# A change to a kernel

A Trainium2 kernel in raw Bass for eight cores. Each change is traced through the code before it is run; then its result is given, and at the end why.

## The reference

~~~python
import math
import jax, jax.numpy as jnp
from jax import lax
import numpy as np
D_MODEL = 1024
BATCH = 4
SEQ = 4096
DEPTH = 2
D_MIX = D_MODEL
N_MIXERS = 4
D_GROUP = D_MIX // N_MIXERS
HEADS_PER_MIXER = 4
HEAD_DIM = D_GROUP // HEADS_PER_MIXER
CHUNK = 128
CONF_KERNEL = 31
POOL_WINDOWS = (2, 4, 8, 16)
SHORT_KERNEL = 3
N_EXPERTS = 16
N_EXPERT_GROUPS = 4
EXPERTS_PER_GROUP = N_EXPERTS // N_EXPERT_GROUPS
TOP_K = 2
D_EXPERT = 512
D_IN_GMLP = 2 * D_GROUP
D_IN_CONF = 2 * D_GROUP
D_IN_POOL = D_GROUP
D_IN_SCONV = 3 * D_GROUP
D_IN = D_IN_GMLP + D_IN_CONF + D_IN_POOL + D_IN_SCONV
ALPHA = (2 * DEPTH) ** 0.25
BETA = (8 * DEPTH) ** -0.25
LN_EPS = 1e-5
RMS_EPS = 1e-6
kernel_name = "hybrid_gmlp_conformer_pool_shortconv_sharedrouter_moe"
def layer_norm(x, g, b):
    xf = x.astype(jnp.float32)
    mu = jnp.mean(xf, -1, keepdims=True)
    var = jnp.mean(jnp.square(xf - mu), -1, keepdims=True)
    y = (xf - mu) * lax.rsqrt(var + LN_EPS)
    return (y * g.astype(jnp.float32) + b.astype(jnp.float32)).astype(x.dtype)
def group_rms_norm(y, g):
    B_, S_, _ = y.shape
    yf = y.astype(jnp.float32).reshape(B_, S_, N_MIXERS, D_GROUP)
    yf = yf * lax.rsqrt(jnp.mean(jnp.square(yf), -1, keepdims=True) + RMS_EPS)
    return (yf.reshape(B_, S_, D_MIX) * g.astype(jnp.float32)).astype(y.dtype)
def causal_depthwise_conv(x, w):
    K, C = w.shape
    return lax.conv_general_dilated(
        x, w[:, None, :].astype(x.dtype), window_strides=(1,),
        padding=[(K - 1, 0)], dimension_numbers=('NWC', 'WIO', 'NWC'),
        feature_group_count=C)
def spatial_gating_mixer(z, ln_g, ln_b, w_s, b_s):
    u, v = jnp.split(z, 2, axis=-1)
    v = layer_norm(v, ln_g, ln_b)
    B_, S_, _ = v.shape
    v = v.reshape(B_, S_ // CHUNK, CHUNK, HEADS_PER_MIXER, HEAD_DIM)
    mask = jnp.tril(jnp.ones((CHUNK, CHUNK), dtype=bool))
    w = jnp.where(mask, w_s, 0).astype(v.dtype)
    s = jnp.einsum('hts,bnshd->bnthd', w, v) + b_s.T[:, :, None].astype(v.dtype)
    return u * s.reshape(B_, S_, D_GROUP)
def conformer_conv_mixer(z, dw_w, dw_b, ln_g, ln_b, pw):
    a, g = jnp.split(z, 2, axis=-1)
    h = a * jax.nn.sigmoid(g)
    h = causal_depthwise_conv(h, dw_w) + dw_b.astype(h.dtype)
    h = jax.nn.silu(layer_norm(h, ln_g, ln_b))
    return h @ pw
def multiscale_pool_mixer(z, w_grp, scale):
    B_, S_, _ = z.shape
    G = len(POOL_WINDOWS)
    zg = z.astype(jnp.float32).reshape(B_, S_, G, HEAD_DIM)
    csum = jnp.pad(jnp.cumsum(zg, axis=1), ((0, 0), (1, 0), (0, 0), (0, 0)))
    windows = jnp.array(POOL_WINDOWS, dtype=jnp.int32)
    t = jnp.arange(S_, dtype=jnp.int32)[:, None]
    lo_idx = jnp.maximum(t + 1 - windows, 0)
    window_sum = csum[:, 1:] - csum[:, lo_idx, jnp.arange(G)]
    count = jnp.minimum(t + 1, windows).astype(jnp.float32)
    pooled = (window_sum / count[None, :, :, None] - zg).astype(z.dtype)
    y = jnp.einsum('bsgd,gde->bsge', pooled, w_grp).reshape(B_, S_, D_GROUP)
    return y * scale
def short_gated_conv_mixer(z, conv_w):
    b_gate, c_gate, h = jnp.split(z, 3, axis=-1)
    return b_gate * causal_depthwise_conv(c_gate * h, conv_w)
def hybrid_mixer(x, w_in, gm_ln_g, gm_ln_b, gm_w_s, gm_b_s, cf_dw_w, cf_dw_b,
                 cf_ln_g, cf_ln_b, cf_pw, pool_w, pool_scale, sc_w, mix_norm_g, w_o):
    z = x @ w_in
    o1 = D_IN_GMLP
    o2 = o1 + D_IN_CONF
    o3 = o2 + D_IN_POOL
    z_a, z_b, z_c, z_d = z[..., :o1], z[..., o1:o2], z[..., o2:o3], z[..., o3:]
    y = jnp.concatenate([
        spatial_gating_mixer(z_a, gm_ln_g, gm_ln_b, gm_w_s, gm_b_s),
        conformer_conv_mixer(z_b, cf_dw_w, cf_dw_b, cf_ln_g, cf_ln_b, cf_pw),
        multiscale_pool_mixer(z_c, pool_w, pool_scale),
        short_gated_conv_mixer(z_d, sc_w),
    ], axis=-1)
    return group_rms_norm(y, mix_norm_g) @ w_o
def grouped_moe(x, router_w, router_b, w_gate, w_up, w_down):
    B_, S_, D = x.shape
    xt = x.reshape(-1, D)
    logits = (xt @ router_w).astype(jnp.float32)
    sel = logits + router_b.astype(jnp.float32)
    grp = sel.reshape(-1, N_EXPERT_GROUPS, EXPERTS_PER_GROUP)
    grp_score = lax.top_k(grp, TOP_K)[0].sum(-1)
    best = jnp.argmax(grp_score, axis=-1)
    in_group = (jnp.arange(N_EXPERTS) // EXPERTS_PER_GROUP)[None, :] == best[:, None]
    masked = jnp.where(in_group, sel, -jnp.inf)
    _, idx = lax.top_k(masked, TOP_K)
    gates = jax.nn.softmax(jnp.take_along_axis(logits, idx, axis=-1), axis=-1)
    dense_gates = (jax.nn.one_hot(idx, N_EXPERTS, dtype=jnp.float32) * gates[..., None]).sum(1)
    y = jnp.zeros(xt.shape, jnp.float32)
    for e in range(N_EXPERTS):
        h = jax.nn.silu(xt @ w_gate[e]) * (xt @ w_up[e])
        y = y + dense_gates[:, e:e + 1] * (h @ w_down[e]).astype(jnp.float32)
    return y.astype(x.dtype).reshape(B_, S_, D)
def setup_inputs(seed: int = 0) -> dict:
    key = jax.random.key(seed)
    ks = jax.random.split(key, 24)
    L = DEPTH
    def nrm(k, shape, scale):
        return jax.random.normal(k, shape, jnp.float32) * scale
    return {
        "x": nrm(ks[0], (BATCH, SEQ, D_MODEL), 1.0),
        "w_in": nrm(ks[1], (L, D_MODEL, D_IN), D_MODEL ** -0.5),
        "gm_ln_g": 1.0 + nrm(ks[2], (L, D_GROUP), 0.02),
        "gm_ln_b": nrm(ks[3], (L, D_GROUP), 0.02),
        "gm_w_s": nrm(ks[4], (L, HEADS_PER_MIXER, CHUNK, CHUNK), CHUNK ** -0.5),
        "gm_b_s": 1.0 + nrm(ks[5], (L, HEADS_PER_MIXER, CHUNK), 0.02),
        "cf_dw_w": nrm(ks[6], (L, CONF_KERNEL, D_GROUP), CONF_KERNEL ** -0.5),
        "cf_dw_b": nrm(ks[7], (L, D_GROUP), 0.02),
        "cf_ln_g": 1.0 + nrm(ks[8], (L, D_GROUP), 0.02),
        "cf_ln_b": nrm(ks[9], (L, D_GROUP), 0.02),
        "cf_pw": nrm(ks[10], (L, D_GROUP, D_GROUP), D_GROUP ** -0.5),
        "pool_w": nrm(ks[11], (L, len(POOL_WINDOWS), HEAD_DIM, HEAD_DIM), HEAD_DIM ** -0.5),
        "pool_scale": 1.0 + nrm(ks[12], (L, D_GROUP), 0.02),
        "sc_w": nrm(ks[13], (L, SHORT_KERNEL, D_GROUP), SHORT_KERNEL ** -0.5),
        "mix_norm_g": 1.0 + nrm(ks[14], (L, D_MIX), 0.02),
        "w_o": nrm(ks[15], (L, D_MIX, D_MODEL), BETA * D_MIX ** -0.5),
        "ln1_g": 1.0 + nrm(ks[16], (L, D_MODEL), 0.02),
        "ln1_b": nrm(ks[17], (L, D_MODEL), 0.02),
        "router_w": nrm(ks[18], (D_MODEL, N_EXPERTS), D_MODEL ** -0.5),
        "router_b": nrm(ks[19], (N_EXPERTS,), 0.01),
        "exp_w_gate": nrm(ks[20], (L, N_EXPERTS, D_MODEL, D_EXPERT), D_MODEL ** -0.5),
        "exp_w_up": nrm(ks[21], (L, N_EXPERTS, D_MODEL, D_EXPERT), D_MODEL ** -0.5),
        "exp_w_down": nrm(ks[22], (L, N_EXPERTS, D_EXPERT, D_MODEL), BETA * D_EXPERT ** -0.5),
        "ln2_g": 1.0 + nrm(ks[23], (L, D_MODEL), 0.02),
        "ln2_b": nrm(jax.random.fold_in(ks[23], 1), (L, D_MODEL), 0.02),
    }
def reference(x, w_in, gm_ln_g, gm_ln_b, gm_w_s, gm_b_s, cf_dw_w, cf_dw_b, cf_ln_g,
              cf_ln_b, cf_pw, pool_w, pool_scale, sc_w, mix_norm_g, w_o, ln1_g, ln1_b,
              router_w, router_b, exp_w_gate, exp_w_up, exp_w_down, ln2_g, ln2_b):
    for l in range(DEPTH):
        m = hybrid_mixer(x, w_in[l], gm_ln_g[l], gm_ln_b[l], gm_w_s[l], gm_b_s[l],
                         cf_dw_w[l], cf_dw_b[l], cf_ln_g[l], cf_ln_b[l], cf_pw[l],
                         pool_w[l], pool_scale[l], sc_w[l], mix_norm_g[l], w_o[l])
        x = layer_norm(ALPHA * x + m, ln1_g[l], ln1_b[l])
        f = grouped_moe(x, router_w, router_b, exp_w_gate[l], exp_w_up[l], exp_w_down[l])
        x = layer_norm(ALPHA * x + f, ln2_g[l], ln2_b[l])
    return x
~~~

## The kernel

This version passes the check below. Parts that the changes do not touch are left out, as marked.

~~~python
from contextlib import ExitStack
import numpy as np
import concourse.bass as bass
import concourse.mybir as mybir
from concourse.bass_utils import run_bass_kernel_spmd
F32 = mybir.dt.float32
BF16 = mybir.dt.bfloat16
I32 = mybir.dt.int32
U32 = mybir.dt.uint32
ALU = mybir.AluOpType
AF = mybir.ActivationFunctionType
AX = mybir.AxisListType
_DSZ = {F32: 4, BF16: 2, I32: 4, U32: 4}
L = 2
D = 1024
# ... lines 16 to 18 left out
HALO = 128
T = TM + HALO
NT = T // 128
NE = 16
DE = 512
NB = 512
ALPHA = float((2 * L) ** 0.25)
LN_EPS = 1e-5
RMS_EPS = 1e-6
BLOCKS = [(0, 128), (128, 512), (640, 512), (1152, 512), (1664, 384), (2048, 128)]
# ... lines 29 to 34 left out
NPP = 90
# ... lines 36 to 45 left out
def _pair_positions():
    def place(want):
# ... lines 48 to 56 left out
                    yield [xs[i]] + rest
        for pos in perms(want):
            if all(even([pos[k] for k, pr in enumerate(PAIRS) if e in pr]) for e in range(4)):
                return pos
# ... lines 61 to 67 stand in the diff
        self.h = handle
        self.dtype = dtype
        self.whole = whole
        self.entries = {}
class Pool:
    def __init__(self, name, P, F, dtype, whole=False):
# ... lines 74 to 83 left out
        self.given = set()
# ... lines 85 to 87 left out
class Tile:
# ... lines 89 to 96 left out
    def __call__(self, f0=0, f1=None, p0=0, p1=None, fn=None, dt=None):
        pl = self.pool
        if f1 is None:
            f1 = pl.F
        if p1 is None:
# ... lines 102 to 104 left out
class Ref:
# ... lines 106 to 113 left out
    def v(self, fn):
        g = self.fn
        return Ref(self.tile, self.p0, self.p1, self.f0, self.f1, fn if g is None else (lambda ap: fn(g(ap))))
# ... lines 117 to 129 left out
    def ap(self):
        a = self.buf.h[self.p0:self.p1, self.f0:self.f1]
        return a if self.fn is None else self.fn(a)
# ... lines 133 to 136 left out
class Op:
    __slots__ = ("E", "fn", "w", "r", "dur", "idx", "npred", "succ", "ready", "kind", "nbytes", "newt", "tiles", "tab",
                 "end", "prio", "engs", "deps", "sk", "val")
class Eng:
    def __init__(self, name, eng):
        self.name = name
        self.e = eng
# ... lines 144 to 150 stand in the diff
        self.nc = nc
        self.st = st
        self.pe = Eng("pe", nc.tensor)
        self.act = Eng("act", nc.scalar)
        self.dve = Eng("dve", nc.vector)
        self.pool = Eng("pool", nc.gpsimd)
        self.sp = Eng("sp", nc.sync)
        self.engs = [self.pe, self.act, self.dve, self.pool, self.sp]
        self.ops = []
        self.sems = {}
        for E in self.engs:
            self.sems[E.name] = st.enter_context(nc.semaphore("t_" + E.name))
# ... lines 163 to 165 left out
        for E, n in ((self.sp, 24), (self.pool, 24)):
            for k in range(n):
                key = "d_%s%d" % (E.name, k)
                self.sems[key] = st.enter_context(nc.semaphore(key))
# ... lines 170 to 174 left out
    def sbpool(self, name, n, F, dt=F32, P=128):
        p = Pool(name, P, F, dt)
        for k in range(n):
            h = self.st.enter_context(self.nc.sbuf_tensor("s_%s%d" % (name, k), [P, F], dt))
            p.slots.append(Buf(h, dt, False))
# ... lines 180 to 183 left out
    def dram(self, name, parts):
        p = Pool(name, 1, parts, F32)
        p.slots.append(Buf(None, F32, False))
        p.free = [(0.0, 0)]
        return Tile(p)
    def add(self, E, fn, w=(), r=(), dur=0.1, kind="c", nbytes=0, tab=None, deps=()):
        o = Op()
        o.E = E
        o.fn = fn
        o.w = list(w)
        o.r = list(r)
        o.dur = dur
        o.idx = len(self.ops)
        o.prio = o.idx + self.prio_shift
        o.kind = kind
        o.nbytes = nbytes
        o.tab = tab
        o.deps = list(deps)
        o.succ = []
        o.npred = 0
        o.ready = 0.0
        o.end = 0.0
        self.ops.append(o)
        return o
    def link(self):
        for o in self.ops:
# ... lines 210 to 223 left out
            preds.pop(o.idx, None)
            o.npred = len(preds)
            for q in preds.values():
                q.succ.append(o)
# ... lines 228 to 233 left out
            for x in o.r:
                h = x.tile.hist
                k = (x.box, False)
                h.setdefault(k, []).append(o)
# ... lines 238 to 241 left out
            for t in o.tiles:
                t.left += 1
                if t.seq is None:
# ... lines 245 to 248 left out
    def spares(self):
        pools = {}
        for o in self.ops:
            for t in o.tiles:
                pools.setdefault(id(t.pool), (t.pool, {}))[1][id(t)] = t
        for p, ts in pools.values():
            ev = []
            for t in ts.values():
                ev.append((t.first, 1))
                ev.append((t.last + 0.5, -1))
            ev.sort()
            live = most = 0
            for _, d in ev:
                live += d
                most = max(most, live)
            p.spare = len(p.slots) - most
            assert p.spare >= 0, (p.name, most, len(p.slots))
    def schedule(self):
        self.link()
        self.spares()
        ready = {E.name: [] for E in self.engs}
        for o in self.ops:
            if o.npred == 0:
# ... lines 272 to 278 stand in the diff
            best = None
            for E in self.engs:
                ef = efree[E.name]
                cand = None
                for o in ready[E.name]:
# ... lines 284 to 286 left out
                    for t in o.tiles:
                        if t.slot is None:
# ... lines 289 to 301 left out
                    if E is self.act and o.tab is not None and tab is not None and o.tab != tab:
# ... lines 303 to 306 left out
                    if cand is None or key < cand[0]:
                        cand = (key, o, s)
                if cand is not None:
                    key = (cand[2], cand[1].prio)
                    if best is None or key < best[0]:
                        best = (key, cand[1], cand[2])
            assert best is not None, ("no operation can start", n, len(order), self.stuck(ready))
# ... lines 314 to 316 left out
            for t in o.tiles:
                if t.slot is None:
                    p = t.pool
                    t.slot = p.free.pop(0)[1]
# ... lines 321 to 324 left out
                    else:
                        p.next_seq += 1
                        while p.next_seq in p.given:
                            p.next_seq += 1
                            q = p.live.get(p.next_seq - 1)
                            if q is not None:
# ... lines 331 to 333 left out
            dur = o.dur
            if E is self.act and o.tab is not None:
                if tab is not None and o.tab != tab:
                    dur += 2.6
# ... lines 338 to 346 stand in the diff
                if o.kind == "r":
                    for e in o.engs:
                        efree[e.name] = max(efree[e.name], efree[e.name] + 0.15)
            o.end = end
            for t in o.tiles:
                t.left -= 1
                if end > (t.hist.get("end") or 0.0):
                    t.hist["end"] = end
                if t.left == 0:
# ... lines 356 to 359 left out
                    p.free.append((t.hist["end"] + LAT, t.slot))
                    p.free.sort()
            for q in o.succ:
                lat = 0.0 if (q.E is E and o.kind == "c" and E is self.pe) else (0.06 if q.E is E else LAT)
                if end + lat > q.ready:
                    q.ready = end + lat
                q.npred -= 1
                if q.npred == 0:
                    ready[q.E.name].append(q)
            order.append(o)
        self.length = max(o.end for o in order)
        return order
    def stuck(self, ready):
        out = []
        for E in self.engs:
            for o in sorted(ready[E.name], key=lambda o: o.prio)[:2]:
                out.append((E.name, o.idx, [(t.pool.name, t.seq, t.pool.next_seq, len(t.pool.free)) for t in o.tiles
                                            if t.slot is None]))
        return out
    def region(self, fn, w, r, engs, dur=0.4, E=None):
        o = self.add(E or self.dve, fn, w, r, dur, "r")
# ... lines 381 to 386 left out
        E.seen[sk] = val
    def emit(self, order):
        for o in order:
            E = o.E
            dma = o.kind == "d"
            need = {}
            for q in o.deps:
# ... lines 394 to 408 left out
            if dma:
# ... lines 410 to 425 left out
            if dma:
# ... lines 427 to 443 left out
        for key, c in self.dcount.items():
            if c:
                self._wait(self.sp, key, c)
def build(n_layers=L, stop=None):
    nc = bass.Bass("TRN2", target_bir_lowering=False)
    def din(name, shape):
        return nc.dram_tensor(name, list(shape), F32, kind="ExternalInput").ap()
    x_d = din("x", [T, D])
    cst_d = din("cst", [128, 352])
    hm_d = din("hm", [128, 2])
    rbb_d = din("rbb", [128, NE])
    pp_d = din("pp", [L, 128, NPP])
    bc3_d = din("bc3", [L, 128, 768])
# ... lines 457 to 469 stand in the diff
    out_d = nc.dram_tensor("out", [TM, D], F32, kind="ExternalOutput").ap()
    with ExitStack() as st:
        pg = Prog(nc, st)
        PE, ACT, DVE, POOL, SP = pg.pe, pg.act, pg.dve, pg.pool, pg.sp
# ... lines 474 to 489 left out
        for k in range(8):
            h = st.enter_context(nc.psum_tensor("ps%d" % k, [128, 512], F32))
            PSP.slots.append(Buf(h, F32, True))
# ... lines 493 to 498 left out
        ZD = pg.dram("zd", 32)
        BWD = [pg.dram("bwd%d" % l, NE * 3) for l in range(L)]
        cst = pg.sb("cst", 352)
        hm = pg.sb("hm", 2)
        rbb = pg.sb("rbb", NE)
# ... lines 504 to 509 left out
        rwb = pg.sb("rwb", 8 * NE, BF16)
        ppb = pg.sbpool("ppb", 2, NPP)
        bc3p = pg.sbpool("bc3", 1, 768)
        pwbp = pg.sbpool("pwb", 1, 512, BF16)
        pbdp = pg.sbpool("pbd", 1, 256, BF16)
# ... lines 515 to 566 left out
        def dd(E, n, two):
            if E is POOL:
                return 0.15 + n * (0.0022 if two else 0.0013)
            return 0.13 + n * 0.0011
        def tt(E, out, a, b, op, n=None):
            pg.add(E, lambda e: e.tensor_tensor(out=out.ap, in0=a.ap, in1=b.ap, op=op), [out], [a, b],
                   dd(E, n or out.n, True))
        def ts(E, out, a, s1, op0, s2=None, op1=None, n=None):
            rr = [a] + [s for s in (s1, s2) if isinstance(s, Ref)]
            if op1 is None:
# ... lines 577 to 584 left out
        def cpy(E, out, in_, n=None):
            n = n or out.n
            if E is ACT:
# ... lines 588 to 592 left out
        def dma(E, out, in_, w, r, nbytes, deps=()):
            pg.add(E, lambda e: e.dma_start(out=val(out), in_=val(in_)), w, r, 1.0 if E is POOL else 0.08, "d", nbytes, deps=deps)
# ... lines 595 to 603 left out
        dma(SP, cst(), cst_d, [cst()], [], 128 * 1408)
        for t, d_ in ((hm, hm_d), (rbb, rbb_d)):
            dma(SP, t(), d_, [t()], [], 8192)
# ... lines 607 to 609 left out
        mset(DVE, epsr(), RMS_EPS)
        cpy(DVE, identb(), identf)
        tt(DVE, uppb(), maskT, identf, ALU.subtract)
        cpy(DVE, iota17(), cst(300, 300 + NT))
# ... lines 614 to 662 stand in the diff
        ahead = []
# ... lines 664 to 670 stand in the diff
            def piece(k):
                t = newk()
                if e in PRE:
                    b_ = BWD[l](e * 3 + k, e * 3 + k + 1)
                    dma(SP, t(), bw_d[l, e, k], [t()], [b_], 128 * 4096 * 2)
                else:
                    v, src = expert_src(l, e, k)
# ... lines 678 to 698 stand in the diff
            for j in range(2):
                tt(DVE, lw.pp(PP_PG + j, PP_PG + j + 1), lw.pp(PP_PSC + j, PP_PSC + j + 1),
                   lw.pp(PP_MG + 2 + j, PP_MG + 3 + j), ALU.mult)
        def load_lnp(l, which, after=()):
            t = Tile(LP)
            dma(SP, t(), lnp_d[l, :, which * 2048:(which + 1) * 2048], [t()], list(after), 128 * 8192)
            return t
        def load_diag(lw):
            lw.dg = [newk(), newk()]
            for j in range(2):
                for k in range(31):
                    c = PP_DW + j * 31 + k
                    o = lw.dg[j](k * 128, (k + 1) * 128)
                    if k % 2:
                        ts(POOL, o, identb(), lw.pp(c, c + 1), ALU.mult, 0.0, ALU.add)
                    else:
                        act(o, identb(), AF.Identity, scale=lw.pp(c, c + 1))
        rsem = [st.enter_context(nc.semaphore("rg%d" % k)) for k in range(17)]
        for a, c in zip(rsem, rsem[1:]):
            assert c.num == a.num + 1
        rswd = [st.enter_context(nc.semaphore("rw%d" % k)) for k in range(L)]
        osem = [[st.enter_context(nc.semaphore("og%d_%d" % (g, k))) for k in range(5)] for g in range(4 * L)]
        regs = [nc.alloc_registers("og%d" % k) for k in range(5)]
        ENGN = [E.name for E in pg.engs]
        def done(E=DVE):
            marks[0] += 1
            o = mark[0:1, marks[0] - 1:marks[0]]
            if E is ACT:
                return nc.scalar.copy(out=o, in_=onesb(0, 1, 0, 1).ap)
            return E.e.memset(o, 0.0)
        class Chain:
            def __init__(self, sems):
                self.sems = sems
                self.keys = [PE, ACT, DVE, "load", "store"]
# ... lines 733 to 739 left out
            def do(self, E, fn, w, r, d=None):
                need = {}
                for lst, wr in ((r, False), (w, True)):
                    for t in lst:
                        for (k, kw), v in self.hist.setdefault(id(t), {}).items():
                            if (wr or kw or t.pool.whole) and not (E is PE and self.keys[k] is PE):
# ... lines 746 to 758 left out
        class Steps:
# ... lines 760 to 798 left out
            def end(self, engs=None):
# ... lines 800 to 804 left out
        def spill_region(l, lw):
# ... lines 806 to 808 left out
            kd = ka
# ... lines 810 to 838 left out
            def tile_body(i):
# ... lines 840 to 892 left out
                S.do(SP, lambda e: e.dma_start(out=xs_d[bass.ds(i + SPILL0, 128), :], in_=x().ap), [], [x], True)
                S.end()
            def store_body(t):
                S = Steps()
                S.do(SP, lambda e: e.dma_start(out=x().ap, in_=xs_d[SPILL0 + t * 128:SPILL0 + (t + 1) * 128, :]), [x], [], True)
# ... lines 898 to 900 left out
                V(lambda e: e.tensor_scalar(out=s2(2, 3).ap, in0=s2(2, 3).ap, scalar1=60000.0 + (0 if l == L - 1 else HALO),
                                            scalar2=None, op0=ALU.add), [s2], [s2])
                V(lambda e: e.tensor_copy(out=rgi(16, 17).ap, in_=s2(2, 3).ap), [rgi], [s2])
                for k, v in S.count.items():
                    S.wait(POOL, k, v)
                scatter_dma(l, x(0, D), rgi(16, 17))(POOL.e).then_inc(rswd[l], 16)
                for E in pg.engs:
                    E.e.wait_ge(rswd[l], 16 * (t + 1))
                S.end()
            def expert_body(ex, gt):
                S = Steps()
                V = lambda fn, w_, r_: S.do(DVE, fn, w_, r_)
                def load(t, src_of):
                    for c in range(2):
                        sf_ = stg[c]
                        i_ = sf_().ap.bitcast(F32)
                        src, dst = src_of(c, i_)
                        S.do(SP, lambda e, src=src, dst=dst: e.dma_start(out=dst, in_=src), [sf_], [], True)
                        o = t(c * 2048, (c + 1) * 2048)
                        if c:
                            S.do(ACT, lambda e, o=o, i_=i_: e.copy(out=o.ap, in_=i_), [t], [sf_])
                        else:
                            V(lambda e, o=o, i_=i_: e.tensor_copy(out=o.ap, in_=i_), [t], [sf_])
                for t, d_ in ((ka, wg_d), (kb, wu_d)):
                    d3 = d_[l].rearrange("n (p k) f -> n p (k f)", k=8)
                    load(t, lambda c, dst, d3=d3: (d3[bass.ds(ex, 1), :, c * 2048:(c + 1) * 2048].rearrange("o p f -> p (o f)"), dst))
                pick(V, gt, s2(4, 5))
                for bk, t in ((b0, ka), (b1, kb)):
                    for fc in range(4):
                        for kc in range(8):
                            S.do(PE, lambda e, bk=bk, t=t, fc=fc, kc=kc: e.matmul(
                                bk(fc * 128, fc * 128 + 128).ap, t(kc * 512 + fc * 128, kc * 512 + fc * 128 + 128).ap,
# ... lines 933 to 941 stand in the diff
                            bk().ap, hT(fc * 128, fc * 128 + 128).ap, kd(fc * 1024 + nh * 512, fc * 1024 + nh * 512 + 512).ap,
                            start=fc == 0, stop=fc == 3), [bk], [hT, kd])
                    V(lambda e, bk=bk, nh=nh: e.scalar_tensor_tensor(
                        out=x(nh * 512, nh * 512 + 512).ap, in0=bk().ap, scalar=s2(4, 5).ap, in1=x(nh * 512, nh * 512 + 512).ap,
                        op0=ALU.mult, op1=ALU.add), [x], [bk, s2, x])
                S.end()
            pg.region(body, w, r, pg.engs, 1.0)
        def group_overflow(l, lw, g):
# ... lines 950 to 959 left out
            def load():
                xb, pt = Tile(BP), bank()
                def fn():
                    C.do(SP, lambda e: e.dma_start(out=xo().ap, in_=xs_d[OV0 + g * 128:OV0 + (g + 1) * 128, :]), [xo], [], "load")
                    C.do(ACT, lambda e: e.activation(out=xb().ap, in_=xo(0, D).ap, func=AF.Identity, scale=1.0 / ALPHA), [xb], [xo])
                part(fn, [xo, xb], [XSD(), ZD()], [SP, ACT], ACT)
                def fn2():
                    for kc in range(8):
                        C.do(PE, lambda e, kc=kc: e.transpose(
                            out=b16(pt, kc * 128, (kc + 1) * 128).ap,
                            in_=xb().ap.rearrange("p (m k) -> p k m", k=8)[:, kc, :], identity=identb().ap), [pt], [xb])
                    C.do(ACT, lambda e: e.copy(out=to().ap, in_=b16(pt, 0, 1024).ap), [to], [pt])
                part(fn2, [pt, to], [xb(), identb()], [PE, ACT], ACT)
# ... lines 973 to 1011 left out
            def store():
                def fn():
# ... lines 1014 to 1030 left out
                    C.wait(POOL, 4)
# ... lines 1032 to 1056 left out
        def make_xT(l, b, xs):
            t0, nb = BLOCKS[b]
            xT = newk()
            for r, x in enumerate(xs):
# ... lines 1061 to 1065 left out
                dst = xT(0, 8 * nb).v(lambda ap, r=r: ap.rearrange("p (k t) -> p k t", k=8)[:, :, r * 128:(r + 1) * 128])
# ... lines 1067 to 1075 left out
        def G_tile(lw, xT, nb, r, y):
# ... lines 1077 to 1109 left out
            dst = y(0, 2 * nb).v(lambda ap: ap.rearrange("p (k t) -> p k t", k=2)[:, :, c0:c0 + 128])
            cpy(ACT, dst, b16(pt, 0, 256).v(lambda ap: ap.rearrange("p (k t) -> p k t", k=2)), n=256)
        def rms_group(lw, yf, nb, gcol, y, c0, sqscale=None):
# ... lines 1113 to 1287 left out
        def router(l, b, lg, xs, cnt_in, gc_in):
# ... lines 1289 to 1335 left out
            sp = sc(8, 8 + nt)
# ... lines 1337 to 1365 left out
            tt(DVE, t2, sf, sp, ALU.mult)
# ... lines 1367 to 1369 left out
            stt(t2, tk, float(SPILL0 + HALO), sf, ALU.add, ALU.subtract)
# ... lines 1371 to 1385 left out
            cpy(POOL, m4(2), tk, n=nt)
            cpy(POOL, m4(3), qf, n=nt)
            for r, x in enumerate(xs):
                i = i0 + r
                cpy(POOL, x(D, D + 4), mt(r * 4, r * 4 + 4))
                ii = sloti(i, i + 1)
                pg.add(POOL, lambda e, x=x, ii=ii: e.indirect_dma_start(
                    out=xs_d[:, :], out_offset=bass.IndirectOffsetOnAxis(ap=ii.ap, axis=0),
                    in_=x().ap, in_offset=None), [XSD(i, i + 1)], [x(), ii, ZD()], 1.2, "d", 128 * XW * 4)
# ... lines 1395 to 1397 left out
        def load_pair(q):
            x = Tile(XP)
            dma(SP, x(), xs_d[q * 128:(q + 1) * 128, :], [x()], [XSD(), ZD()], 128 * XW * 4)
            return x
        def scatter_dma(l, x, ii):
            d_, n = (out_d, TM) if l == L - 1 else (x1_d, T)
            return lambda e: e.indirect_dma_start(
                out=d_[:, :], out_offset=bass.IndirectOffsetOnAxis(ap=ii.ap, axis=0), in_=x.ap, in_offset=None,
# ... lines 1406 to 1412 stand in the diff
                pos = POSA if g % 2 == 0 else POSB
                for k in ks:
                    x = load_pair(g * 6 + k)
# ... lines 1416 to 1459 left out
            def finish(g, ks, tiles):
# ... lines 1461 to 1467 left out
                for j, k in enumerate(ks):
# ... lines 1469 to 1472 left out
                    ts(DVE, tokf(q, q + 1), tokf(q, q + 1), 60000.0 + (0 if last else HALO), ALU.add)
# ... lines 1474 to 1480 left out
            for g in range(4):
# ... lines 1482 to 1485 left out
                for e4 in range(4):
                    w = lw.ex[g * 4 + e4]
# ... lines 1488 to 1492 left out
                    drop(3)
# ... lines 1494 to 1497 left out
                    if g == 0 and e4 == 3:
                        more()
                if g < 3:
                    finish(g, (2, 4, 5), cur)
                    prep(g + 1, (1, 4, 2), nxt)
                else:
# ... lines 1504 to 1519 stand in the diff
            mset(DVE, spm(), 0.0)
            for b, (t0, nb) in enumerate(BLOCKS):
                so = last and b == 0
                end = b == len(BLOCKS) - 1
# ... lines 1524 to 1526 left out
                if b == 0 and l == 0:
                    drop(0, 4)
                xT = make_xT(l, b, xs)
                if b == 0:
                    if l == 0:
                        load_params(0, lw)
                        lw.after = [lw.win[3]()]
                        load_diag(lw)
                        stream.pop(0)
                        drop(0, 9)
                        lw.ln1 = load_lnp(0, 0, lw.after)
                        ts(POOL, lw.ln1(), lw.ln1(), ALPHA, ALU.mult, 0.0, ALU.add, n=2048)
                        lw.after = []
                    stream.pop(0)
                if b:
                    drop(0, 10)
                if not end:
                    t1, n1 = BLOCKS[b + 1]
                    deps = [lw.win[1].load] if l == 0 and b == 0 else pg.ops[-1:]
                    ahead_x = [load_x(l, t1 // 128 + r, deps) for r in range(n1 // 128)]
                    if l == 0 and b == 1:
                        zero_rows(pg.ops[-1:])
                        zeroed.append(pg.ops[-1])
# ... lines 1550 to 1557 left out
                if end:
                    drop(1, 10)
# ... lines 1560 to 1562 left out
                if end:
                    drop(3, 10)
                P_section(lw, xT, nb, st_, ys and ys[1], t0 == HALO, so)
# ... lines 1566 to 1570 left out
                drop(1, 9 if end else 10)
                if end:
                    drop(2, 9)
# ... lines 1574 to 1581 left out
                if end:
                    drop(2, 7)
# ... lines 1584 to 1589 left out
            assert not ahead
# ... lines 1591 to 1599 left out
            cpy(DVE, lw.nsp(), p(0, 1))
        def YV(t, off):
            return lambda a, c: t(off + a, off + c)
        dma(POOL, rwb(), rw_d.rearrange("(p k) n -> p (k n)", k=8), [rwb()], [], 128 * 512)
# ... lines 1604 to 1609 stand in the diff
            want_w_o(l, lw)
            stream.append(None)
            for e in range(NE):
                want_expert(l, lw, e)
        for l, lw in enumerate(lws):
            nx = lws[l + 1] if l + 1 < L else None
# ... lines 1616 to 1623 stand in the diff
                ts(POOL, nx.ln1(), nx.ln1(), ALPHA, ALU.mult, 0.0, ALU.add, n=2048)
        order = pg.schedule()
        pg.emit(order)
        build.stats = (len(order), pg.length)
    return nc
_CACHE = {}
def _host_consts(half):
    cst = np.zeros((128, 352), np.float32)
    cst[:, 0:128] = np.eye(128, dtype=np.float32)
    s = np.arange(128)
    cst[:, 128:256] = (s[:, None] <= s[None, :]).astype(np.float32)
    cst[:, 256] = s
    cst[:, 257] = TRASH0 + s
    wins = np.array([2, 4, 8, 16])
    for j in range(2):
        w = wins[2 * j + (s // 64)].astype(np.float32)
        cst[:, 296 + j] = 1.0 / w
        t = np.arange(16, dtype=np.float32)[None, :]
        if half == 0:
            cst[:, 264 + j * 16:264 + (j + 1) * 16] = 1.0 / np.minimum(t + 1.0, w[:, None])
        else:
            cst[:, 264 + j * 16:264 + (j + 1) * 16] = 1.0 / w[:, None]
    cst[:, 348:352] = OV0 + 128.0 * np.arange(4, dtype=np.float32)[None, :]
    cst[:, 300:300 + NQ] = np.arange(NQ, dtype=np.float32)[None, :]
    for i in range(NT):
        cst[:, 330 + i] = (i - 1) * 128 + s
    hm = np.zeros((128, 2), np.float32)
    hm[98:, 0] = float(half)
    hm[:, 1] = float(half)
    return cst, hm
def kernel(x, w_in, gm_ln_g, gm_ln_b, gm_w_s, gm_b_s, cf_dw_w, cf_dw_b, cf_ln_g, cf_ln_b, cf_pw, pool_w,
# ... lines 1655 to 1660 stand in the diff
    lnp = np.zeros((L, 128, 4096), np.float32)
    gmwT = np.zeros((L, 128, 512), np.float32)
    pbd = np.zeros((L, 256, 128), np.float32)
    cf_dw_w, cf_dw_b, cf_ln_g, cf_ln_b = f(cf_dw_w), f(cf_dw_b), f(cf_ln_g), f(cf_ln_b)
    pool_scale, sc_w, mix_norm_g, gm_b_s = f(pool_scale), f(sc_w), f(mix_norm_g), f(gm_b_s)
    gm_w_s, pool_w = f(gm_w_s), f(pool_w)
    for l in range(L):
        for j in range(2):
            ch = slice(j * 128, (j + 1) * 128)
            pp[l, :, PP_DW + j * 31:PP_DW + (j + 1) * 31] = cf_dw_w[l][:, ch].T
            pp[l, :, PP_DWB + j] = cf_dw_b[l][ch]
            pp[l, :, PP_CLG + j] = cf_ln_g[l][ch]
            pp[l, :, PP_CLB + j] = cf_ln_b[l][ch]
            pp[l, :, PP_PSC + j] = pool_scale[l][ch]
            pp[l, :, PP_SCW + j * 3:PP_SCW + (j + 1) * 3] = sc_w[l][:, ch].T
        for c in range(6):
            pp[l, :, PP_MG + c] = mix_norm_g[l][256 + c * 128:256 + (c + 1) * 128]
        pp[l, :, PP_BS:PP_BS + 4] = gm_b_s[l].T
        bc3[l, :, 0:256] = f(gm_ln_g)[l][None, :]
        bc3[l, :, 256:512] = f(gm_ln_b)[l][None, :]
        bc3[l, :, 512:768] = mix_norm_g[l][None, 0:256]
# ... lines 1682 to 1687 left out
        for g in range(4):
            c, q = g // 2, g % 2
            pbd[l, c * 128 + q * 64:c * 128 + (q + 1) * 64, q * 64:(q + 1) * 64] = pool_w[l, g]
# ... lines 1691 to 1698 stand in the diff
        bi, half = c // 2, c % 2
        xc = np.zeros((T, D), np.float32)
        xc[HALO:] = x[bi, half * TM:(half + 1) * TM]
        if half == 1:
            xc[:HALO] = x[bi, TM - HALO:TM]
# ... lines 1704 to 1706 left out
        in_maps.append(m)
# ... lines 1708 to 1710 left out
    out = np.zeros((4, SEQ, D), np.float32)
# ... lines 1712 to 1715 left out
~~~

## The check

Each version is built for the chip and then run in the instruction-level simulator with its race detector on. The run must end, and the outputs must be finite and agree with the reference within bounds. A version can fail by a data race, a semaphore race, a deadlock, NaN or inf, wrong values, a read of memory that it has not written, or a refusal by the build. The simulator fills memory that was never written with NaN and refuses most reads of bytes that still belong to an earlier tile.

## Change 1, to the kernel above

~~~diff
--- before.py
+++ after.py
@@ -61,7 +61,8 @@
         return None
     return place((0, 2, 4, 5, 6, 10)), place((3, 7, 8, 9, 11, 13))
 POSA, POSB = _pair_positions()
-PRE = (4, 6, 8, 10, 11, 13, 14, 15)
+PRE = (0, 1, 2, 5, 7, 9, 11, 13)
+TICKS = 38
 NPOS = 14
 class Buf:
     def __init__(self, handle, dtype, whole):
@@ -144,7 +145,7 @@
         self.ticket = 0
         self.seen = {}
 LAT = 0.14
-DMA_BW = 0.34e6
+DMA_BW = {"sp": 0.26e6, "pool": 0.34e6}
 DMA_LAT = 2.0
 class Prog:
     def __init__(self, nc, st):
@@ -272,7 +273,7 @@
                 ready[o.E.name].append(o)
         efree = {E.name: 0.0 for E in self.engs}
         tab = None
-        dma_free = 0.0
+        dma_free = {"sp": 0.0, "pool": 0.0}
         order = []
         n = len(self.ops)
         while len(order) < n:
@@ -338,9 +339,14 @@
                 tab = o.tab
             if o.kind == "d":
                 efree[E.name] = s + dur
-                st = max(s + dur, dma_free)
-                dma_free = st + o.nbytes / DMA_BW
-                end = dma_free + DMA_LAT
+                q = E.name
+                p = "pool" if q == "sp" else "sp"
+                st = max(s + dur, dma_free[q])
+                d = o.nbytes / DMA_BW[q]
+                both = min(d, max(0.0, dma_free[p] - st))
+                dma_free[p] += both
+                dma_free[q] = st + d + both
+                end = dma_free[q] + DMA_LAT
             else:
                 end = s + dur
                 efree[E.name] = end
@@ -457,13 +463,13 @@
     lnp_d = din("lnp", [L, 128, 4096])
     gmwT_d = din("gmwT", [L, 128, 512])
     pbd_d = din("pbd", [L, 256, 128])
-    w_in_d = din("w_in", [L, D, 2048])
-    w_o_d = din("w_o", [L, D, D])
+    w_in_d = din("w_in", [L, 4, 128, 4096])
+    w_o_d = din("w_o", [L, 2, 128, 4096])
     cf_pw_d = din("cf_pw", [L, 256, 256])
     rw_d = din("router_w", [D, NE])
     wg_d = din("exp_w_gate", [L, NE, D, DE])
     wu_d = din("exp_w_up", [L, NE, D, DE])
-    wd_d = din("exp_w_down", [L, NE, DE, D])
+    wd_d = din("exp_w_down", [L, NE, 128, 4096])
     xs_d = nc.dram_tensor("xs_rows", [NROWS, XW], F32).ap()
     x1_d = nc.dram_tensor("x1_rows", [T, D], F32).ap()
     bw_d = nc.dram_tensor("bw", [L, NE, 3, 128, 4096], BF16).ap()
@@ -614,49 +620,49 @@
         def zero_rows(deps):
             zt = Tile(XO)
             mset(DVE, zt(), 0.0)
-            dma(SP, x1_d[0:HALO, :], zt(0, D), [ZD(31, 32)], [zt(0, D)], 128 * D * 4)
+            dma(SP, x1_d[0:HALO, :], zt(0, D), [ZD(31, 32)], [zt(0, D)], 128 * D * 4, deps=deps)
             for q in range(NQ + 5):
                 dma(SP, xs_d[q * 128:(q + 1) * 128, :], zt(), [ZD(q, q + 1)], [zt()], 128 * XW * 4, deps=deps)
         class W:
             pass
         stream = []
         inuse = [0]
+        copied = set()
         def newk():
             inuse[0] += 1
             return Tile(KP)
         def drop(n, most=11):
             inuse[0] -= n
-            while stream and stream[0] is not None and inuse[0] < most:
-                stream.pop(0)()
+            while stream and stream[0] is not None and inuse[0] < most and (stream[0][0] is None or stream[0][0] in copied):
+                stream.pop(0)[1]()
+        def halves(ap):
+            return ap.rearrange("p (c n) -> p c n", c=2)
         def want_w_in(l, lw):
             lw.win = [None] * 4
             def piece(c):
                 t = newk()
-                dma(POOL, t().v(lambda ap: ap.rearrange("p (k n) -> p k n", k=8)),
-                    w_in_d[l, :, c * 512:(c + 1) * 512].rearrange("(p k) n -> p k n", k=8), [t()], [], 128 * 4096 * 4)
+                dma(POOL, t().v(halves), halves(w_in_d[l, c]), [t()], [], 128 * 4096 * 4)
                 t.load = pg.ops[-1]
                 lw.win[c] = t
             for c in range(4):
-                stream.append(lambda c=c: piece(c))
+                stream.append((None, lambda c=c: piece(c)))
         def want_w_o(l, lw):
             lw.wo = [None] * 2
             def piece(c):
                 t = newk()
-                dma(POOL, t().v(lambda ap: ap.rearrange("p (k n) -> p k n", k=4)),
-                    w_o_d[l, c * 512:(c + 1) * 512, :].rearrange("(k p) n -> p k n", p=128), [t()], lw.after, 128 * 4096 * 4)
+                dma(POOL, t().v(halves), halves(w_o_d[l, c]), [t()], lw.after, 128 * 4096 * 4, deps=lw.odeps)
                 lw.wo[c] = t
             for c in range(2):
-                stream.append(lambda c=c: piece(c))
+                stream.append((None, lambda c=c: piece(c)))
         def expert_src(l, e, k):
             if k < 2:
-                return (lambda ap: ap.rearrange("p (c n) -> p c n", c=2),
-                        (wg_d, wu_d)[k][l, e].rearrange("(p c k) n -> p c (k n)", c=2, k=4))
-            return (lambda ap: ap.rearrange("p (k n) -> p k n", k=4),
-                    wd_d[l, e].rearrange("(k p) n -> p k n", p=128))
+                return halves, (wg_d, wu_d)[k][l, e].rearrange("(p c k) n -> p c (k n)", c=2, k=4)
+            return halves, halves(wd_d[l, e])
         def copy_ahead(l, e, k):
             deps = pg.ops[-1:]
             if l == 0:
                 deps = deps + zeroed[-1:]
+            copied.add((l, e, k))
             v, src = expert_src(l, e, k)
             dma(POOL, v(bw_d[l, e, k]), src, [BWD[l](e * 3 + k, e * 3 + k + 1)], [], 128 * 4096 * 6, deps=deps)
         zeroed = []
@@ -664,7 +670,7 @@
         ticks = [0]
         def tick(l):
             ticks[0] += 1
-            if ahead and ticks[0] % 2 == 0:
+            while ahead and (3 * len(PRE) - len(ahead)) * TICKS < ticks[0] * 3 * len(PRE):
                 copy_ahead(l, *ahead.pop(0))
         def want_expert(l, lw, e):
             lw.ex[e] = [None] * 3
@@ -678,21 +684,21 @@
                     dma(POOL, t().v(v), src, [t()], lw.after, 128 * 4096 * 4)
                 lw.ex[e][k] = t
             for k in range(3):
-                stream.append(lambda k=k: piece(k))
-        def load_params(l, lw):
+                stream.append(((l, e, k) if e in PRE else None, lambda k=k: piece(k)))
+        def load_params(l, lw, deps=()):
             lw.pp = Tile(ppb)
             lw.bc3 = Tile(bc3p)
             lw.pwb = Tile(pwbp)
             lw.pbd = Tile(pbdp)
             lw.wm = Tile(wmp)
-            dma(SP, lw.pp(), pp_d[l], [lw.pp()], [], 128 * NPP * 4)
-            dma(SP, lw.bc3(), bc3_d[l], [lw.bc3()], [], 128 * 768 * 4)
+            dma(SP, lw.pp(), pp_d[l], [lw.pp()], [], 128 * NPP * 4, deps=deps)
+            dma(SP, lw.bc3(), bc3_d[l], [lw.bc3()], [], 128 * 768 * 4, deps=deps)
             wst = Tile(FP)
-            dma(SP, wst(0, 512), gmwT_d[l], [wst(0, 512)], [], 128 * 2048)
+            dma(SP, wst(0, 512), gmwT_d[l], [wst(0, 512)], [], 128 * 2048, deps=deps)
             dma(POOL, lw.pwb().v(lambda ap: ap.rearrange("p (k n) -> p k n", k=2)),
-                cf_pw_d[l].rearrange("(k p) n -> p k n", p=128), [lw.pwb()], [], 256 * 1024)
+                cf_pw_d[l].rearrange("(k p) n -> p k n", p=128), [lw.pwb()], [], 256 * 1024, deps=deps)
             dma(POOL, lw.pbd().v(lambda ap: ap.rearrange("p (k n) -> p k n", k=2)),
-                pbd_d[l].rearrange("(k p) n -> p k n", p=128), [lw.pbd()], [], 256 * 512)
+                pbd_d[l].rearrange("(k p) n -> p k n", p=128), [lw.pbd()], [], 256 * 512, deps=deps)
             tt(DVE, lw.wm().v(lambda ap: ap.rearrange("p (h t) -> p h t", h=4)),
                wst(0, 512).v(lambda ap: ap.rearrange("p (h t) -> p h t", h=4)),
                maskT.v(lambda ap: ap.rearrange("p (o t) -> p o t", o=1).to_broadcast([128, 4, 128])), ALU.mult, n=512)
@@ -933,9 +939,7 @@
                                 xt(kc * 128, kc * 128 + 128).ap, start=kc == 0, stop=kc == 7), [bk], [t, xt])
                 S.do(ACT, lambda e: e.activation(out=sg(0, 512).ap, in_=b0().ap, func=AF.Silu), [sg], [b0])
                 V(lambda e: e.tensor_tensor(out=hT(0, 512).ap, in0=sg(0, 512).ap, in1=b1().ap, op=ALU.mult), [hT], [sg, b1])
-                d4 = wd_d[l].rearrange("n (k p) f -> n p k f", p=128)
-                load(kd, lambda c, dst: (d4[bass.ds(ex, 1), :, 2 * c:2 * c + 2, :].rearrange("o p k f -> p (o k) f"),
-                                         dst.rearrange("p (k f) -> p k f", k=2)))
+                load(kd, lambda c, dst: (wd_d[l][bass.ds(ex, 1), :, c * 2048:(c + 1) * 2048].rearrange("o p f -> p (o f)"), dst))
                 for nh, bk in ((0, b2), (1, b3)):
                     for fc in range(4):
                         S.do(PE, lambda e, bk=bk, nh=nh, fc=fc: e.matmul(
@@ -1406,7 +1410,7 @@
                 bounds_check=bound[n], oob_is_err=False)
         def scatter_out(l, x, ii, w):
             pg.add(POOL, scatter_dma(l, x, ii), [w], [x, ii, ZD()], 1.2, "d", 128 * 4096)
-        def moe_layer(l, lw, more):
+        def moe_layer(l, lw, nx, more):
             last = l == L - 1
             xst = [newk() for _ in range(4)]
             def prep(g, ks, tiles):
@@ -1504,16 +1508,19 @@
                     for k in (2, 4, 5):
                         finish(g, (k,), cur)
             drop(4)
+            after = pg.ops[-1:]
             spill_region(l, lw)
-            stream and stream.pop(0)
-            drop(0, 7)
+            if stream:
+                nx.odeps = after
+                stream.pop(0)
+                drop(0, 7)
         def mixer_layer(l, lw):
             last = l == L - 1
             st_ = State()
             st_.h = st_.z = st_.c = None
             st_.nb = 0
             ahead.extend((e, k) for e in PRE for k in range(3))
-            ticks[0] = 1
+            ticks[0] = 0
             cnt, gcn = Tile(cntp), Tile(gcntp)
             mset(DVE, cnt(), 0.0)
             mset(DVE, gcn(), 0.0)
@@ -1604,6 +1611,7 @@
         lws = [W() for _ in range(L)]
         for l, lw in enumerate(lws):
             lw.after = []
+            lw.odeps = []
             lw.ex = [None] * NE
             want_w_in(l, lw)
             stream.append(None)
@@ -1616,8 +1624,8 @@
             mixer_layer(l, lw)
             def more(l=l, nx=nx):
                 if nx is not None:
-                    load_params(l + 1, nx)
-            moe_layer(l, lw, more)
+                    load_params(l + 1, nx, pg.ops[-1:])
+            moe_layer(l, lw, nx, more)
             if nx is not None:
                 load_diag(nx)
                 nx.ln1 = load_lnp(l + 1, 0)
@@ -1655,6 +1663,7 @@
            pool_scale, sc_w, mix_norm_g, w_o, ln1_g, ln1_b, router_w, router_b, exp_w_gate, exp_w_up,
            exp_w_down, ln2_g, ln2_b):
     f = lambda a: np.ascontiguousarray(np.asarray(a, dtype=np.float32))
+    rows = lambda a, shape: np.ascontiguousarray(a).reshape(shape)
     x = f(x)
     pp = np.zeros((L, 128, NPP), np.float32)
     bc3 = np.zeros((L, 128, 768), np.float32)
@@ -1691,8 +1700,10 @@
     rbb = np.ascontiguousarray(np.broadcast_to(f(router_b)[None, :], (128, NE))).astype(np.float32)
     shared = {
         "pp": pp, "bc3": bc3, "lnp": lnp, "gmwT": gmwT, "pbd": pbd, "rbb": rbb,
-        "w_in": f(w_in), "w_o": f(w_o), "cf_pw": f(cf_pw), "router_w": f(router_w),
-        "exp_w_gate": f(exp_w_gate), "exp_w_up": f(exp_w_up), "exp_w_down": f(exp_w_down),
+        "w_in": rows(f(w_in).reshape(L, 128, 8, 4, 512).transpose(0, 3, 1, 2, 4), (L, 4, 128, 4096)),
+        "w_o": rows(f(w_o).reshape(L, 2, 4, 128, D).transpose(0, 1, 3, 2, 4), (L, 2, 128, 4096)),
+        "cf_pw": f(cf_pw), "router_w": f(router_w), "exp_w_gate": f(exp_w_gate), "exp_w_up": f(exp_w_up),
+        "exp_w_down": rows(f(exp_w_down).reshape(L, NE, 4, 128, D).transpose(0, 1, 3, 2, 4), (L, NE, 128, 4096)),
     }
     in_maps = []
     for c in range(NCORES):
~~~

### Trace

1. The diff, hunk by hunk.
- `PRE` gets new expert numbers; `TICKS = 38` is new.
- `DMA_BW` and `dma_free` become dictionaries keyed "sp"/"pool"; the scheduler's DMA time model changes.
- DRAM inputs `w_in`, `w_o`, `exp_w_down` become `[.., 128, 4096]`.
- `zero_rows` passes `deps` on the `x1_d` DMA too.
- `stream` entries become `(key, fn)`; `drop` gates on the set `copied`; `halves` is the new view.
- `tick` paces copies by `TICKS`.
- `load_params` takes `deps`; `want_w_o` takes `lw.odeps`.
- `expert_body` loads `wd_d` by columns.
- `moe_layer` gets `nx` and sets `nx.odeps`; `ticks[0]` starts at 0.
- The host permutes three weights.

2. `PRE` and `TICKS`. `ahead` receives 8 × 3 = 24 entries. The loop condition is `(24 - len(ahead)) * 38 < ticks * 24`.
- Tick 1: 0 < 24 issues one; then 38 < 24 is false.
- Tick 2: 38 < 48 issues the second. Tick 3: 76 < 72 is false. Tick 4: 76 < 96 issues the third.
- Tick 19: the bound is 456, so copies go out while issued × 38 < 456. Issued 11 gives 418, and 12 gives 456, which is not less. Twelve are out.
- Tick 37: 23 × 38 = 874 < 888, so the 24th goes out.

Does `assert not ahead` still hold? It needs 37 calls of `tick` per layer. The old code started at 1 and issued on even values, so its 24th copy came at value 48, after 47 calls. Unless a left-out line drained the list, there are at least 47 calls. The calls themselves are left out; nothing printed drains `ahead` otherwise.

3. The DMA time model. `q = E.name` must be "sp" or "pool". DMA semaphores are created only for `((self.sp, 24), (self.pool, 24))`, and the printed DMAs added through `pg.add` with kind "d" use SP or POOL, so no KeyError shows. `both` is never negative, so times stay finite and nondecreasing.

Do the new local names damage anything? `n` is untouched. `q` is rebound by `for q in o.succ`. `p` becomes a string, and the release code then does `p.free.append(...)`. The binding before it is in left-out lines 356 to 359. Before the change, without a binding there, `p` at that point would have come from an earlier loop, which binds it only for a tile without a slot. An operation releasing an older tile would have used another pool, so the release code has to bind `p` itself. No printed line points the other way.

Changed times alter the static order. Does that matter to safety? Readiness still comes from `npred`, a slot returns only when `t.left == 0`, and emission computes `need` from history. Each engine's stream is a projection of one global order, so a wait always points to an earlier entry.

4. Host layouts against the old views.
- `w_in`: the old tile had `[p, k*512+n] = w_in[p*8+k, c*512+n]`. `reshape(L,128,8,4,512)` is (l,p,k,c,n), and `transpose(0,3,1,2,4)` gives (l,c,p,k,n). For p=1, k=2, c=3, n=5 both name row 10, column 1541, at tile column 1029. Equal.
- `w_o`: the old view was row `c*512 + k*128 + p` at column `k*1024+n`. `reshape(L,2,4,128,D)` is (l,c,k,p,n), transposed to (l,c,p,k,n). Equal.
- `exp_w_down`: the old view was row `k*128+p`. `reshape(L,NE,4,128,D)` then `(0,1,3,2,4)` gives (l,e,p,k,n). Equal.

Sizes agree: 8×512 = 4×1024 = 4096. The dictionary names are the declared input names.

5. The device views. `halves` splits `[128, 4096]` into `[128, 2, 2048]` on both sides, with the partition in dim 0 of the SBUF side. The tiles are bf16 and the sources fp32, so this is a casting DMA. The Trainium skill's page on DMA bandwidth and descriptors ties a cast to GpSimd, and these are issued by `dma(POOL, ...)`. The pre-copied pieces read `bw_d`, which is BF16, through `dma(SP, ...)`, with no cast. Runs of 2048 elements keep descriptor counts small.

6. `expert_body`. Formerly c took k = 2c and 2c+1 into `p (k f)`. Now columns `c*2048:(c+1)*2048` hold the same two k blocks of 1024. The source is `[1,128,2048]` rearranged to `[128,2048]`; `dst` is `i_`, the same fp32 staging view that the `wg_d` load fills with an identical slice form. The lambda returns a pair as `src, dst = src_of(c, i_)` expects. The matmuls read `kd(fc*1024 + nh*512, ...)`, which matches row `fc*128+p`. Closed.

7. Can expert 0 be read from `bw_d` before it is copied? Experts 0, 1 and 2 are now early in the stream, so this is the key question. The piece reads `[b_]`, and the copy writes `[BWD[l](e*3+k, e*3+k+1)]`. If the read were traced first there would be no read-after-write edge. The gate is `stream[0][0] is None or stream[0][0] in copied`. The entry key is `(l, e, k)` and `copy_ahead` adds `(l, e, k)` before its DMA is traced, in the same call, so no drop intervenes. The read is therefore traced after the write, and history orders them by completion. The layer number is in the key, so layer 0's copies cannot open layer 1's gate.

8. Can the gate starve a consumer? Experts 0 to 2 are the first nine copies; the ninth goes at tick 13 (8×38 = 304 < 312). Expert 5's third is the twelfth copy, at tick 18 (11×38 = 418 < 432). All are out before the mixer ends, and each later `drop` loops until `inuse` reaches its limit. Experts 3 and 4 carry key None. During MoE every key is open, so the stream behaves as before and `inuse` keeps the same ceiling; `newk` sees no larger population.

9. Stream markers. Layer 0: four w_in pieces, None popped after `load_diag`, `drop(0, 9)` traces two w_o pieces, None popped, then experts. At the end of layer 0's MoE the front must be the None after layer 1's w_in. `if stream:` is true, `nx` is `lws[1]`, and `nx.odeps = after` is set before `drop(0, 7)` runs the two pieces; 4 held gives 5 and then 6. In layer 1 the stream is empty after expert 15, so `nx` = None is not touched. `lw.odeps = []` exists for layer 0. No raw callable or bare lambda remains in the printed appends.

10. New dependencies. `after = pg.ops[-1:]` precedes the region, and `more` passes `pg.ops[-1:]`. Could one form a cycle with slot order? Each names an operation traced earlier, so trace order remains a valid order, and `spares` asserts the slot count along it. The last operation may be a DMA or a region; emission of `need` for `o.deps` is left out, but `load_x` already receives `lw.win[1].load`, a DMA on POOL, and `copy_ahead` receives arbitrary last operations. A region as a dependency is possible, and its handling is not printed. Extra edges cannot remove ordering. `zero_rows` receives its `deps` as a parameter, and `zeroed` is read by slice, so an empty list is fine at tick 1.

11. Weighing. The layouts match element by element, the gate keeps write before read, and the new edges point backwards. The riskiest new access is the SP load of expert 0 from `bw_d`, closed by `stream[0][0] in copied` together with the `BWD` read and write boxes. What remains is unseen: the number of `tick` calls, the binding of `p` at release, and a region used as a dependency. The forecast is that the version passes.

Verdict before the run: it passes the check (chance of passing: 90 in 100).

### Result

The version passed the check. It also gave the right result on a Trainium2 chip.

## Why change 1 passed

A near version produced NaN or inf:

~~~text
NonfiniteError: bw has 524288 nan elements, 100%
~~~

From that version to this one:

~~~diff
--- before.py
+++ after.py
@@ -628,4 +628,5 @@
         stream = []
         inuse = [0]
+        copied = set()
         def newk():
             inuse[0] += 1
@@ -633,6 +634,6 @@
         def drop(n, most=11):
             inuse[0] -= n
-            while stream and stream[0] is not None and inuse[0] < most:
-                stream.pop(0)()
+            while stream and stream[0] is not None and inuse[0] < most and (stream[0][0] is None or stream[0][0] in copied):
+                stream.pop(0)[1]()
         def halves(ap):
             return ap.rearrange("p (c n) -> p c n", c=2)
@@ -645,5 +646,5 @@
                 lw.win[c] = t
             for c in range(4):
-                stream.append(lambda c=c: piece(c))
+                stream.append((None, lambda c=c: piece(c)))
         def want_w_o(l, lw):
             lw.wo = [None] * 2
@@ -653,5 +654,5 @@
                 lw.wo[c] = t
             for c in range(2):
-                stream.append(lambda c=c: piece(c))
+                stream.append((None, lambda c=c: piece(c)))
         def expert_src(l, e, k):
             if k < 2:
@@ -662,4 +663,5 @@
             if l == 0:
                 deps = deps + zeroed[-1:]
+            copied.add((l, e, k))
             v, src = expert_src(l, e, k)
             dma(POOL, v(bw_d[l, e, k]), src, [BWD[l](e * 3 + k, e * 3 + k + 1)], [], 128 * 4096 * 6, deps=deps)
@@ -683,5 +685,5 @@
                 lw.ex[e][k] = t
             for k in range(3):
-                stream.append(lambda k=k: piece(k))
+                stream.append(((l, e, k) if e in PRE else None, lambda k=k: piece(k)))
         def load_params(l, lw, deps=()):
             lw.pp = Tile(ppb)
~~~

The change puts experts 0, 1 and 2 into `PRE`, so pieces near the head of `stream` now load from `bw_d`, which `copy_ahead` fills only gradually as `tick` runs. `BWD[l](e * 3 + k, e * 3 + k + 1)` orders the load after the copy only if the copy was traced first. A load traced earlier has no writer to wait for, and the later copy comes after it.

The gate `stream[0][0] is None or stream[0][0] in copied` keeps the order: `copied.add((l, e, k))` stands in the same call that traces the copy, and the key carries the layer.

The near version lacks exactly `copied`, the gate and the keys. Its message reports 524288 NaN elements, 100%. That is 128 × 4096, one whole piece of `bw` read before any copy wrote it. The message names no expert; a first piece of expert 0 is likely. The deciding rule comes from the code (dependencies follow trace order) and from the checker's NaN fill. In the kernel before the change, `PRE` began with expert 4, so unkeyed experts 0 to 3 stood in front. That later position, not a gate, gave the copies their head start.

The trace in hindsight. Step 7 decided it: it asked whether the load could be traced before the copy and closed that with the key test. The recount agrees: the ninth copy goes at tick 13 (304 < 312), the twelfth at tick 18 (418 < 432), the twenty-fourth at tick 37 (874 < 888), against 47 calls under the old pacing. Steps 2 and 8 rested on left-out `tick` calls, step 3 on the left-out binding of `p`, and step 10 on left-out handling of `o.deps`. The pass settles that the build and the simulated run meet no fault there; whether a region ever serves as a dependency stays unprinted.

To carry over. When a change makes an earlier consumer read from a DRAM staging buffer that is filled at a paced rate, check that each read is traced after its own write, since a dependency tracker that follows trace order cannot add that edge later.
